# A change to a kernel

A Trainium2 kernel in raw Bass. Each change is traced through the code before it is run; then its result is given, and at the end why.

## The inputs

From the reference program:

~~~python
D_MODEL = 2048
BATCH = 1
SEQ = 256
DEPTH = 1
CHUNK = 64
MIX_WIDTH = D_MODEL
GLA_HEADS = 4
GLA_DV = MIX_WIDTH // 2 // GLA_HEADS
GLA_DK = GLA_DV // 2
GLA_GATE_RANK = 16
GLA_TAU = 16.0
RET_HEADS = 4
RET_DV = MIX_WIDTH // 2 // RET_HEADS
RET_DK = RET_DV
ROPE_BASE = 10000.0
PEER_HEADS = 8
PEER_NKEYS = 128
PEER_N = PEER_NKEYS * PEER_NKEYS
PEER_QDIM = 256
PEER_TOPK = 16
PEER_TOKEN_BLOCK = 128
LN_EPS = 1e-5
DEEPNORM_ALPHA = (2 * DEPTH) ** 0.25
DEEPNORM_BETA = (8 * DEPTH) ** -0.25
PROJ_SIZES = (GLA_HEADS * GLA_DK, GLA_HEADS * GLA_DK, GLA_HEADS * GLA_DV, GLA_HEADS * GLA_DV, GLA_GATE_RANK,
              RET_HEADS * RET_DK, RET_HEADS * RET_DK, RET_HEADS * RET_DV, RET_HEADS * RET_DV)
PROJ_COLS = sum(PROJ_SIZES)
VALUE_SLOTS = (2, 7)
kernel_name = "hybrid_gla_retention_peer_block"
_drawn_inputs = setup_inputs
def setup_inputs(seed: int = 0) -> dict:
    key = jax.random.key(seed)
    ks = jax.random.split(key, 16)
    f32 = jnp.float32
    def nrm(k, shape, scale):
        return jax.random.normal(k, shape, f32) * scale
    col_scale = jnp.concatenate([jnp.full((n,), DEEPNORM_BETA if i in VALUE_SLOTS else 1.0, f32)
                                 for i, n in enumerate(PROJ_SIZES)])
    return {
        "x": nrm(ks[0], (BATCH, SEQ, D_MODEL), 1.0),
        "w_in": nrm(ks[1], (DEPTH, D_MODEL, PROJ_COLS), D_MODEL ** -0.5) * col_scale,
        "w_gla_gate_up": nrm(ks[2], (DEPTH, GLA_GATE_RANK, GLA_HEADS * GLA_DK), GLA_GATE_RANK ** -0.5),
        "b_gla_gate": nrm(ks[3], (DEPTH, GLA_HEADS * GLA_DK), 0.1),
        "gla_norm_g": 1.0 + nrm(ks[4], (DEPTH, GLA_HEADS * GLA_DV), 0.02),
        "ret_norm_g": 1.0 + nrm(ks[5], (DEPTH, RET_HEADS * RET_DV), 0.02),
        "w_out": nrm(ks[6], (DEPTH, MIX_WIDTH, D_MODEL), MIX_WIDTH ** -0.5 * DEEPNORM_BETA),
        "ln1_g": 1.0 + nrm(ks[7], (DEPTH, D_MODEL), 0.02),
        "ln1_b": nrm(ks[8], (DEPTH, D_MODEL), 0.02),
        "w_peer_q": nrm(ks[9], (DEPTH, D_MODEL, PEER_HEADS * PEER_QDIM), D_MODEL ** -0.5),
        "peer_subkeys": nrm(ks[10], (DEPTH, PEER_HEADS, 2, PEER_NKEYS, PEER_QDIM // 2), (PEER_QDIM // 2) ** -0.5),
        "peer_u": nrm(ks[11], (DEPTH, PEER_N, D_MODEL), D_MODEL ** -0.5),
        "peer_v": nrm(ks[12], (DEPTH, PEER_N, D_MODEL), DEEPNORM_BETA),
        "ln2_g": 1.0 + nrm(ks[13], (DEPTH, D_MODEL), 0.02),
        "ln2_b": nrm(ks[14], (DEPTH, D_MODEL), 0.02),
    }
def setup_inputs(seed=0):
    import zlib
    import numpy as np
    out = dict(_drawn_inputs(seed))
    spreads = {}
    factors = {'gla_norm_g': 3.24, 'ret_norm_g': 3.302, 'ln2_g': 2.781, 'ln2_b': 2.788}
    for name, (base, spread) in spreads.items():
        noise = np.random.default_rng([zlib.crc32(name.encode()), seed]).standard_normal(out[name].shape)
        drawn = base * np.exp(spread * noise) if base else spread * noise
        out[name] = jnp.asarray(drawn.astype(out[name].dtype))
    for name, factor in factors.items():
        out[name] = (out[name] * factor).astype(out[name].dtype)
    return out
~~~

## The kernel

This version passes the check below. Parts that the changes do not touch are left out, as marked.

~~~python
import numpy as np
from contextlib import ExitStack
import concourse.bass as bass
from concourse import mybir
F32 = mybir.dt.float32
F32R = mybir.dt.float32r
U32 = mybir.dt.uint32
ALU = mybir.AluOpType
ACT = mybir.ActivationFunctionType
AX = mybir.AxisListType
P = 128
T, D = 256, 2048
TT, KT = T // P, D // P
# ... lines 14 to 16 left out
RH, RDK, RDV = 4, 256, 256
RANK = 16
PH, NK, TOPK = 8, 128, 16
COL = 512
EPS = 1e-5
ALPHA = 2 ** 0.25
LOW = -3.0e38
GQ, GV, GLR = 0, 1024, 3072
RQ, RV = GLR + RANK, GLR + RANK + 2048
U_PICK, U_TURN, U_SPREAD = 25, 51, 64
FAR = 768
S_CHUNK, S_FIRST = (5, 4), 2
S_PAIR = sum(S_CHUNK)
# ... lines 30 to 35 stand in the diff
A_END, V_END, B_END, O_END, Q_END = 6, 10, 14, 18, 22
STEPS = 8
VRING = 8
LEAD = 3
RING, HI_RING = 8, 4
LEVELS = 6
LOG_GAMMA = np.log(1.0 - 2.0 ** (-5.0 - np.arange(RH, dtype=np.float32))).astype(np.float32)
KEEP = {"ident": P, "iota": P}
MIX = {"cos": T, "sin": T, "scan": T, "masks": (LEVELS + 1) * P, "decay": 3 * RH * P}
def constants():
    c = {}
    c["ident"] = np.eye(P, dtype=np.float32)
# ... lines 48 to 57 left out
    scale = np.float32(RDK ** -0.5)
    tiles = lambda g: [np.where(m // CH <= n // CH, np.exp(g * np.abs(m - n).astype(np.float32)), 0) * scale] * 2 + \
        [np.exp(g * (P + n - m).astype(np.float32)) * scale]
# ... lines 61 to 65 left out
def build(nc, x, w_in, w_up, b_gate, gla_g, ret_g, w_out, ln1_g, ln1_b, w_q, subkeys, peer_u, peer_v,
          ln2_g, ln2_b, keep_c, mix_c, out):
    ctx = ExitStack()
    with ctx:
        sem = lambda name: ctx.enter_context(nc.semaphore(name))
        base = -(-nc.sbuf_base // 64) * 64
        K = 1024
        def at(name, off, shape, dt=F32):
            return nc.alloc_sbuf_tensor_at(name, shape, dt, offset=base + off)
        BIG, HT, WRK, CST = 0, 128 * K, 160 * K, 200 * K
        act_w = at("act_w", BIG, [P, 2, T // 4, P // 2, 4])
        xT = at("xT", HT, [P, 2, KT, T], F32R)
        xT_hi, xT_lo = xT[:, 0], xT[:, 1]
        raw = at("raw", BIG, [P, RING, 2 * COL])
        w_lo = at("w_lo", BIG, [P, RING, 2 * COL], F32R)
        w_hi = at("w_hi", BIG + 32 * K, [P, HI_RING, 2 * COL], F32R)
# ... lines 82 to 91 left out
        small = at("small", CST + 6656, [P, 200])
# ... lines 93 to 102 left out
        ln_rows = at("ln_rows", CST + 5632, [P, 2, KT])
# ... lines 104 to 106 left out
        n_perm = at("n_perm", BIG + 80 * K, [P, TT, D])
        qT = at("qT", BIG + 64 * K, [P, 2 * PH, T])
        sk_raw = at("sk_raw", BIG + 96 * K, [P, 2 * PH, P])
        skT = at("skT", BIG + 104 * K, [P, 2 * PH, P])
# ... lines 111 to 144 left out
        sp_gate = at("sp_gate", CST + 5632, [P, P])
# ... lines 146 to 163 left out
        ident = cols(keepc, KEEP, "ident")
        iota = cols(keepc, KEEP, "iota")
        mc = lambda name: cols(mixc, MIX, name)
        bias4 = small[:, 0:4]
        stat6 = small[:, 8:8 + 96].rearrange("p (n s) -> p n s", s=6)
        mv = small[:, 104:136].rearrange("p (n s) -> p n s", s=2)
        rstd = small[:, 136:152]
        power = small[:, 152:168]
        var16 = small[:, 168:184]
        last_e = small[:, 184:200]
        shift = small[:, 184:186]
        gmax = small[:, 184:200]
# ... lines 176 to 179 left out
        ps = ctx.enter_context(nc.psum_tensor("ps", [P, 8, 512], F32))
        def bank(i, n=1):
            return ps[:, i:i + n, :].rearrange("p a b -> p (a b)")
# ... lines 183 to 188 left out
            return row.rearrange("p (q t) -> p q t", t=4)
        def u_bank(i):
            return bank((0, 1, 7)[i % 3])
        def slot(j, f):
            return (4 * j + f) % UR
        keep_in, mix_in, glrw_in, wup_in = sem("keep_in"), sem("mix_in"), sem("glrw_in"), sem("wup_in")
        wup_zero, glr_half = sem("wup_zero"), sem("glr_half")
        x_in = [sem(f"x_in{i}") for i in range(4)]
        x_half, raw_half, hi_half, lo_half = sem("x_half"), sem("raw_half"), sem("hi_half"), sem("lo_half")
# ... lines 198 to 203 stand in the diff
        far_sb, lvl_free, o_mm, o_norm = sem("far_sb"), sem("lvl_free"), sem("o_mm"), sem("o_norm")
        rot_done, rs_mm, ra_done, ro_mm, ro_norm = (sem(n) for n in ("rot_done", "rs_mm", "ra_done", "ro_mm", "ro_norm"))
        sig_done, stat_done, rstd_done, gains_in = (sem(n) for n in ("sig_done", "stat_done", "rstd_done", "gains_in"))
        x2_in, ln1_in, y_half, h1_out, h1_in, h1_made = (sem(n) for n in ("x2_in", "ln1_in", "y_half", "h1_out", "h1_in", "h1_made"))
        ln1_rows_in = sem("ln1_rows_in")
        n_block = sem("n_block")
        busy_rows = sem("busy_rows")
        sk_in, sk_mm, sk_sb, score_mm, score_sb = (sem(n) for n in ("sk_in", "sk_mm", "sk_sb", "score_mm", "score_sb"))
        soft_d, soft_e, ijg_done, ijg_mm, ijg_sb = (sem(n) for n in ("soft_d", "soft_e", "ijg_done", "ijg_mm", "ijg_sb"))
        u_in = [sem(f"u_in{s}") for s in range(3)]
        ut_done, uhi_done, ulo_done, uparts_free, gelu_done, gelu_free = (
            sem(n) for n in ("ut_done", "uhi_done", "ulo_done", "uparts_free", "gelu_done", "gelu_free"))
        cross_done, u_sum = sem("cross_done"), sem("u_sum")
        iota_done, ones_done, hot_done, spread_mm, spread_free = sem("iota_done"), sem("ones_done"), sem("hot_done"), sem("spread_mm"), sem("spread_free")
        v_in = [sem(f"v_in{i}") for i in range(4)]
        v_hi_done, m_hi_done, v_lo_done, v_free, sum_done = sem("v_hi_done"), sem("m_hi_done"), sem("v_lo_done"), sem("v_free"), sem("sum_done")
        tok_in, picks_done, picks_out, picks_in, gate_in = (sem(n) for n in ("tok_in", "picks_done", "picks_out", "picks_in", "gate_in"))
        near_out, far_done = sem("near_out"), sem("far_done")
        far_out = [sem(f"far_out{s}") for s in range(2)]
        act_in = [sem(f"act_in{s}") for s in range(2)]
        row_in = [sem(f"row_in{s}") for s in range(S_SLOTS)]
        row_added, far_added = sem("row_added"), sem("far_added")
        last_in, y_done, y_pool, out_done = sem("last_in"), sem("y_done"), sem("y_pool"), sem("out_done")
        v_late, late_hi, late_lo, bank_read, gain_ps, shift_ps, shift_done, n_done = (sem(n) for n in ("v_late", "late_hi", "late_lo", "bank_read", "gain_ps", "shift_ps", "shift_done", "n_done"))
        ln_stat, ln_rstd = sem("ln_stat"), sem("ln_rstd")
        win = w_in[0]
        w_rows = lambda w, k: w[2 * k * P:2 * (k + 1) * P, :].rearrange("(k p) n -> p k n", p=P)
        wq_rows = w_q[0].rearrange("(q f l) n -> q l f n", q=4, f=KT)
        u_rows = peer_u[0].rearrange("(i b l) (q d) -> i q l b d", b=4, l=32, q=4)
        v_rows = peer_v[0].rearrange("(i j) d -> i j d", j=P)
        def raw_count(g):
            return 16 * (g + 1) if not isinstance(g, int) or g < O_END else 16 * O_END + 64 * (g + 1 - O_END)
        def used(g, k=STEPS - 1):
            return RING + STEPS * g + k + 1
        def freed(g):
            return g + 1 if g < A_END - 2 else g + 1 - (A_END - 2)
        block = ctx.enter_context(nc.Block())
        @block.sync
        def _(sp):
            def load_step(g, k, w, col):
                sp.wait_ge(step_free, STEPS * g + k + 1)
                sp.dma_start(raw[:, k, :].rearrange("p (k n) -> p k n", k=2), w_rows(w, k)[:, :, bass.ds(col, COL)]).then_inc(raw_in[k], 16)
            def load(g, w, col):
                for k in range(STEPS):
                    load_step(g, k, w, col)
            sp.sem_inc(step_free, RING)
# ... lines 250 to 271 left out
            for g in range(A_END, B_END):
                half, first = divmod(g - A_END, 4)
                load(g, win, (GV if first < 2 else RV) + 2 * COL * half + COL * (first % 2))
                if g == V_END + 1:
                    sp.wait_ge(ro_mm, RH)
                    sp.dma_start(x_again[:], x[0].rearrange("(a p) d -> p a d", p=P)).then_inc(x2_in, 16)
                    with nc.allow_non_contiguous_dma(reason="2 x 2048 values, one channel a partition"):
                        for n, w in enumerate((ln1_g, ln1_b)):
                            for q in range(4):
                                sp.dma_start(ln_rows[32 * q:32 * q + 32, n, :], w[0].rearrange("(q f l) -> q l f", q=4, f=KT)[q]).then_inc(ln1_in, 16)
# ... lines 282 to 293 left out
            sp.wait_ge(acc_free, freed(B_END + 1))
            sp.dma_start(sk_raw[:], subkeys[0].rearrange("h s k d -> k (h s) d")).then_inc(sk_in, 16)
            for g in range(O_END, Q_END):
                col = (g - O_END) * COL
                for k in range(STEPS):
                    sp.wait_ge(step_free, STEPS * g + k + 1)
# ... lines 300 to 306 left out
            sp.wait_ge(tr_lo, 24)
# ... lines 308 to 336 left out
            def load_v(i, s, freed=None, halves=range(2)):
                for h in halves:
                    if freed is not None:
                        sp.wait_ge(v_free, freed + 2 * s + h + 1)
# ... lines 341 to 375 left out
                for s in range(4 if ii < P // 4 - 1 else 2):
                    load_v(ii * 4 + s, s, ii * 8)
                if ii == LN2_TURN:
                    sp.wait_ge(far_added, 1)
                    for h in range(2):
                        sp.dma_start(ln2g_sb[:, half_row(h)], ln2_g[0:1, half_row(h)].to_broadcast([P, HALF])).then_inc(last_in, 16)
            def store(a, b, done, n):
                c = slice(b * COL, (b + 1) * COL)
                sp.wait_ge(done, n)
                sp.dma_start(out[0, a * P:(a + 1) * P, c], h1_again[:, a, c]).then_inc(out_done, 16)
# ... lines 386 to 405 stand in the diff
        def _(act):
            def hi_steps(g, ks):
                for k in ks:
                    act.wait_ge(raw_in[k], raw_count(g))
                    act.wait_ge(step_free, used(g, k - HI_RING))
                    act.activation(w_hi[:, k % HI_RING, :], raw[:, k, :], ACT.Copy).then_inc(hi_done, 1)
            def evac_n(g, dst, tile):
                act.wait_ge(step_free, used(g))
                act.activation(dst[:, tile:tile + 4, :], bank(2 * (g % 2), 2).rearrange("p (a b) -> p a b", a=4), ACT.Copy).then_inc(acc_free, 1)
            def evac_t(g):
                act.wait_ge(step_free, used(g))
                act.activation(proj_v[:, :, (g - A_END) * COL:(g - A_END + 1) * COL], ps[:, 2 * (g % 2):2 * (g % 2) + 2, :], ACT.Copy).then_inc(acc_free, 1)
            def gate(g):
                act.wait_ge(step_free, used(g))
                if g > V_END:
                    act.wait_ge(acc_free, freed(g + 1))
                act.activation(sig[:], ps[:, 2 * (g % 2):2 * (g % 2) + 2, :], ACT.Sigmoid).then_inc(sig_done, 1)
            def level_exp(l):
# ... lines 424 to 428 left out
                act.activation(lvl_x, lvl_e[:].rearrange("p h t -> p (h t)"), ACT.Exp, scale=-1.0).then_inc(lvl_exp, 1)
            def later_turns(g, use, lead=LEAD):
                for k in range(4, STEPS):
                    hi_steps(g, (k,))
                    act_turn(act, use, k - 4 + lead)
                for c in range(4 + lead, 8):
                    act_turn(act, use, c)
            act.dma_start(keepc[:], keep_c[:, 0:2 * P]).then_inc(keep_in, 16)
            act.wait_ge(raw_half, 16)
            act.activation(w_hi[:, 0, 0:COL], raw[:, 0, 0:COL], ACT.Copy).then_inc(hi_half, 1)
            act_turn(act, 0, 0)
            act.wait_ge(raw_in[0], 16)
            act.activation(w_hi[:, 0, COL:2 * COL], raw[:, 0, COL:2 * COL], ACT.Copy).then_inc(hi_done, 1)
            hi_steps(0, (1,))
            act_turn(act, 0, 1)
            hi_steps(0, (2,))
            act_turn(act, 0, 2)
            hi_steps(0, (3,))
            later_turns(0, 0, lead=3)
            act.wait_ge(glrw_in, 16)
            act.activation(glr_both[:], glr_raw[:], ACT.Copy).then_inc(glrw_hi, 1)
            hi_steps(1, range(4))
            evac_n(0, proj_n, 0)
            hi_steps(1, (4,))
            act.wait_ge(glr_done, 1)
            act.activation(glr_x[0:STACK, :], bank(4)[0:STACK, T:2 * T], ACT.Copy).then_inc(glr_half, 1)
            hi_steps(1, (5, 6))
            act.wait_ge(logit_done, 1)
            act.wait_ge(wup_in, 48)
            for h in range(GH):
                act.activation(lvl_e[:, h, :], bank(5, 2)[:, h * T:(h + 1) * T], ACT.Abs, bias=bias4[:, h:h + 1])
            act.drain()
            hi_steps(1, (7,))
            act.activation(lvl_q[:], lvl_e[:], ACT.Exp, scale=-1.0)
            act.drain()
            act.activation(lvl_k[:], lvl_q[:], ACT.Ln, bias=1.0).then_inc(logsig_act, 1)
            hi_steps(2, range(4))
            evac_n(1, proj_n, 4)
            hi_steps(2, (4, 5))
# ... lines 468 to 471 left out
            hi_steps(2, (6, 7))
            hi_steps(3, range(STEPS))
            for g in range(4, A_END + 1):
                hi_steps(g, (0,))
                level_exp(2 * g - 8)
                hi_steps(g, (1, 2, 3, 4))
                level_exp(2 * g - 7)
                hi_steps(g, (5, 6, 7))
            for g in range(A_END + 1, B_END):
                hi_steps(g, range(4))
                evac_t(g - 1) if g <= V_END else gate(g - 1)
                hi_steps(g, range(4, STEPS))
            for c in range(3):
                act_turn(act, 1, c)
                hi_steps(B_END, (c,))
            act_turn(act, 1, 3)
            gate(B_END - 1)
            for c in range(4, 8):
                hi_steps(B_END, (c - 1,))
                act_turn(act, 1, c)
# ... lines 492 to 503 stand in the diff
                act_scaled_turn(act, k)
            def evac_scores(n):
                if n == 0:
                    act.wait_ge(h1_made, TT)
                act.wait_ge(score_mm, n + 1)
                act.activation(scores[:, :, 4 * n:4 * n + 4, :].rearrange("p a r k -> p a (r k)"), ps[:, 4 + 2 * (n % 2):6 + 2 * (n % 2), :], ACT.Copy).then_inc(score_sb, 1)
            for g in range(O_END + 1, Q_END):
                hi_steps(g, (0,))
                if g > O_END + 1:
                    evac_scores(g - O_END - 2)
                hi_steps(g, (1, 2, 3))
                evac_n(g - 1, qT, 4 * (g - 1 - O_END))
                hi_steps(g, range(4, STEPS))
            evac_scores(2)
            def u_high(ii, j, fs):
                for f in fs:
                    act.wait_ge(ut_done, ii * 24 + 4 * j + f + 1)
                    act.activation(u_hi[:, slot(j, f), :], u_t[:, slot(j, f), :], ACT.Copy).then_inc(uhi_done, 1)
            def cross(ii, j, late):
                act.wait_ge(uparts_free, ii * 24 + 4 * j + UR + 4)
                act.activation(cross_sb[late][:], u_bank(j)[:, T:2 * T], ACT.Copy).then_inc(cross_done, 1)
# ... lines 525 to 537 left out
            def ones(n):
                act.activation(act_w[:, 1, 4 * n:4 * n + 4].rearrange("p q (a i) t -> p (q a) (i t)", i=P // 4), iota.unsqueeze(1).to_broadcast([P, 8, P]),
                               ACT.Copy, bias=1.0, scale=0.0).then_inc(ones_done, 1)
            u_high(0, 0, range(4))
            u_high(0, 1, (0, 1))
            evac_n(Q_END - 1, qT, 4 * (Q_END - 1 - O_END))
# ... lines 544 to 548 left out
            act.activation(iota_ps, iota, ACT.Copy).then_inc(iota_done, 1)
# ... lines 550 to 557 left out
            for i in range(U_TURN // 6 * 6, U_SPREAD + 2):
                u_tile(i // 6, i % 6, 1)
                if i == U_TURN + 1:
                    act.wait_ge(ijg_mm, 1)
                    act.activation(pick_i[:], bank(4)[:, 0:T], ACT.Copy).then_inc(ijg_sb, 1)
# ... lines 563 to 584 left out
            def v_first(s):
                act.wait_ge(v_in[s], 32)
                act.wait_ge(uparts_free, UR + 4 * (P - 1) + 2 * s + 1)
                act.activation(v_hi[:, 2 * s, :], v_raw[:, 2 * s, :], ACT.Copy).then_inc(v_hi_done, 1)
                act.wait_ge(spread_free, P - U_SPREAD)
                act.activation(by_four(m_hi[:, s, :]), tile_w(0, s), ACT.Copy).then_inc(m_hi_done, 1)
# ... lines 591 to 594 left out
                act.activation(v_hi[:, 2 * s + 1, :], v_raw[:, 2 * s + 1, :], ACT.Copy).then_inc(v_hi_done, 1)
            def m_high(dst, i, half, done):
                act.activation(by_four(dst), tile_w(half, i - P // 2 * half), ACT.Copy).then_inc(done, 1)
            def v_high(ii, s, half):
                act.wait_ge(v_in[s], ii * 32 + 32)
                act.wait_ge(v_free, ii * 8 + 2 * s + 5)
                act.activation(v_hi[:, 2 * (s % 2), :], v_raw[:, 2 * s, :], ACT.Copy).then_inc(v_hi_done, 1)
                act.wait_ge(v_free, ii * 8 + 2 * s + 6)
                m_high(m_hi[:, s % 2, :], ii * 4 + s, half, m_hi_done)
                act.activation(v_hi[:, 2 * (s % 2) + 1, :], v_raw[:, 2 * s + 1, :], ACT.Copy).then_inc(v_hi_done, 1)
            def v_high_late(t):
                act.wait_ge(v_late, 64)
                for h in range(2):
                    act.activation(v_hi_late[:, 2 * t + h, :], v_late_raw[:, 2 * t + h, :], ACT.Copy).then_inc(late_hi, 1)
# ... lines 609 to 628 left out
            for s in range(2):
                act.wait_ge(v_in[s], P // 4 * 32)
                act.activation(v_hi_end[:, 2 * s, :], v_raw[:, 2 * s, :], ACT.Copy).then_inc(v_hi_done, 1)
                m_high(m_hi4[:, s, :], P - 4 + s, 1, m_hi_done)
            for s in range(2):
                act.activation(v_hi_end[:, 2 * s + 1, :], v_raw[:, 2 * s + 1, :], ACT.Copy).then_inc(v_hi_done, 1)
            def last_scaled(a, b, n):
                act.wait_ge(shift_done, n)
                act.activation(h1_again[:, a, b * COL:(b + 1) * COL], h1_again[:, a, b * COL:(b + 1) * COL], ACT.Identity,
                               bias=shift[:, a:a + 1], scale=rstd[:, a:a + 1]).then_inc(n_done, 1)
            act.wait_ge(last_in, 64)
            for b in range(4):
                act.wait_ge(bank_read, b + 1)
                act.activation(bank(b), ln2g_sb[:, b * COL:(b + 1) * COL], ACT.Copy).then_inc(gain_ps, 1)
            for b in (2, 3):
                last_scaled(0, b, 1)
            for b in range(3):
                act.wait_ge(bank_read, 5 + b)
                act.activation(bank(4 + b), ln2b_sb[:, b * COL:(b + 1) * COL], ACT.Copy).then_inc(shift_ps, 1)
# ... lines 648 to 651 left out
        def norm_apply(dve, o, gain, shift, a, done):
            dve.scalar_tensor_tensor(o, o, mv[:, a, 0:1], gain, ALU.subtract, ALU.mult)
            dve.drain()
            dve.scalar_tensor_tensor(o, o, rstd[:, a:a + 1], shift, ALU.mult, ALU.add).then_inc(done, 1)
        def part(row, f0, n):
            return row.rearrange("p (q f l) -> p q f l", q=4, f=KT)[:, :, f0:f0 + n, :]
        def turn_lo(dve, use, c):
            dve.wait_ge(tr_hi, use * 8 + c + 1)
            sl = slice(2 * c, 2 * c + 2)
            dve.tensor_tensor(xT_lo[:, sl, :].rearrange("p a b -> p (a b)"), bank(4 + c % 4),
                              xT_hi[:, sl, :].rearrange("p a b -> p (a b)").bitcast(F32), ALU.subtract).then_inc(tr_lo, 1)
        @block.vector
        def _(dve):
            def w_low(k, done):
                dve.tensor_tensor(w_lo[:, k, 0:COL], raw[:, k, 0:COL], w_hi[:, k, 0:COL].bitcast(F32), ALU.subtract).then_inc(done, 1)
# ... lines 667 to 679 left out
            dve.tensor_tensor(glrT[0:STACK, :], bank(4)[0:STACK, 0:T], glr_x[0:STACK, :], ALU.add).then_inc(glrT_done, 1)
# ... lines 681 to 697 left out
            dve.wait_ge(acc_free, 2 + 2)
# ... lines 699 to 726 left out
            def rotate(g):
                dve.wait_ge(step_free, used(g))
# ... lines 729 to 738 left out
                dve.tensor_tensor(dst[:, :, 1, :], t2, rot_tmp[:, :, 1, :], ALU.add).then_inc(rot_done, 1)
            x4 = lvl_x.rearrange("p (h t) -> p h t", h=GH)
            for l in range(LEVELS):
                m = CH >> (l + 1)
                blocks = lambda t: t[:].rearrange("p h (c n) -> p (h c) n", n=2 * m)
# ... lines 744 to 746 left out
                dve.tensor_tensor(blocks(lvl_e), bb, bb[:, :, m - 1:m].to_broadcast([P, GH * T // (2 * m), 2 * m]), ALU.subtract).then_inc(lvl_diff, 1)
# ... lines 748 to 778 left out
            dve.scalar_tensor_tensor(v4, v4, EPS, mva[:, :, 0:4, 1], ALU.add, ALU.add).then_inc(stat_done, 1)
# ... lines 780 to 784 left out
            def ret_norm():
# ... lines 786 to 789 left out
                dve.tensor_scalar(pairs(var16)[:, :, 4:8], mva[:, :, 4:8, 1], EPS, None, ALU.add).then_inc(stat_done, 1)
# ... lines 791 to 796 left out
            def mix_block(n):
                g = V_END + n
                z = ps[:, 2 * (g % 2):2 * (g % 2) + 2, :]
# ... lines 800 to 803 left out
                for h in (2 * n, 2 * n + 1):
                    c = slice(h * GDV, (h + 1) * GDV)
# ... lines 806 to 808 left out
                ins.then_inc(acc_free, 1)
# ... lines 810 to 818 left out
            for g in range(B_END, O_END - 1):
                c = slice((g - B_END) * COL, (g - B_END + 1) * COL)
                dve.wait_ge(step_free, used(g))
                dve.scalar_tensor_tensor(y_sb[:, :, c], x_again[:, :, c], float(ALPHA),
                                         ps[:, 2 * (g % 2):2 * (g % 2) + 2, :], ALU.mult, ALU.add).then_inc(acc_free, 1)
                dve.drain()
                stat_block(dve, y_sb, g - B_END)
            def y_last(a):
                g, c = O_END - 1, slice(3 * COL, 4 * COL)
                ins = dve.scalar_tensor_tensor(y_sb[:, a, c], x_again[:, a, c], float(ALPHA), ps[:, 2 * (g % 2) + a, :], ALU.mult, ALU.add)
                if a:
                    ins.then_inc(acc_free, 1)
                dve.drain()
                dve.bn_stats(stat6[:, 4 * a + 3, :], y_sb[:, a, c])
                dve.drain()
                dve.bn_aggr(mv[:, a, :], stat6[:, 4 * a:4 * a + 4, :])
                dve.drain()
                dve.tensor_scalar(var16[:, a:a + 1], mv[:, a:a + 1, 1], EPS, None, ALU.add).then_inc(ln_stat, 1)
            in_perm = lambda row, f0, n: row.rearrange("p (f q l) -> p q f l", f=KT, q=4)[:, :, f0:f0 + n, :]
            def ln1_block(f0, n, a):
                dve.wait_ge(ln_rstd, 1 + a)
                dve.tensor_scalar(in_perm(n_perm[:, a, :], f0, n), part(y_sb[:, a, :], f0, n), mv[:, a, 0:1], rstd[:, a:a + 1],
# ... lines 841 to 859 stand in the diff
            for a in range(TT):
                dve.tensor_tensor(part(h1_rows[:, a, :], 0, KT), in_perm(n_perm[:, a, :], 0, KT), part(ln1g_sb[:], 0, KT), ALU.mult)
            dve.drain()
            for a in range(TT):
                dve.tensor_tensor(h1_rows[:, a, :], h1_rows[:, a, :], ln1b_sb[:], ALU.add).then_inc(h1_made, 1)
            def u_quarter(ii, j, f, three=False):
                s = j % 3 if three else j % 2
                if f == 0:
                    if three:
                        before = 2 * (ii - 1) + j // 3 + 3 * (s < 2)
# ... lines 870 to 877 left out
            def route_best(stage, part):
# ... lines 879 to 892 left out
                elif stage == 3:
# ... lines 894 to 897 left out
                    for n in sums:
                        h = n % PH
                        dve.tensor_tensor(cand[:, n, :].rearrange("p (a b) -> p a b", a=TOPK),
                                          v[:, h, 0, :].unsqueeze(2).to_broadcast([P, TOPK, TOPK]),
                                          v[:, h, 1, :].unsqueeze(1).to_broadcast([P, TOPK, TOPK]), ALU.add)
# ... lines 903 to 924 left out
            def route_pick(s, a, stage, part):
# ... lines 926 to 935 left out
                else:
                    dve.tensor_reduce(ijg[:, s, a, h0 * TOPK:(h0 + 4) * TOPK], pick, AX.X, ALU.add).then_inc(ijg_done, 1)
# ... lines 938 to 951 left out
            def u_add(ii, j, late=0):
                dve.wait_ge(cross_done, ii * 6 + j + 1)
                z = u_bank(j)[:, 0:T]
                dve.tensor_tensor(z, z, cross_sb[late][:], ALU.add).then_inc(u_sum, 1)
# ... lines 956 to 971 left out
            def place_picks():
                i, j = ijg[:, 0, 1, :], ijg[:, 1, 1, :]
                near, far, later = (pick_tmp[:, n, :] for n in range(3))
# ... lines 975 to 988 left out
                dve.tensor_tensor(pick_at[:, 0, :], far, near, ALU.add).then_inc(picks_done, 1)
# ... lines 990 to 1055 left out
            def row_add(n, j):
# ... lines 1057 to 1061 left out
                dve.scalar_tensor_tensor(far_sum[:], sp_rows[:, c, :], sp_w[:, slice(k, k + 1) if isinstance(n, int) else bass.ds(k, 1)], far_sum[:],
                                         ALU.mult, ALU.add).then_inc(row_added, 1)
# ... lines 1064 to 1092 left out
            dve.wait_ge(gate_in, 16)
# ... lines 1094 to 1102 left out
            for s in range(4):
                v_low(P // 4 - 2, s, 1, added=[(S_PAIRS, s)] if s < P - S_PAIRS * S_PAIR else ())
                if s == 1:
# ... lines 1106 to 1108 left out
                    dve.scalar_tensor_tensor(far, far, float(ALPHA), far_sum[:], ALU.mult, ALU.add).then_inc(far_added, 1)
# ... lines 1110 to 1121 left out
            def last_bank(a, b):
                c = slice(b * COL, (b + 1) * COL)
                if (a, b) != (1, 3):
# ... lines 1125 to 1127 left out
                    dve.scalar_tensor_tensor(o, o, float(ALPHA), bank(4 * a + b)[:, 0:n], ALU.mult, ALU.add).then_inc(bank_read, 1)
                dve.drain()
                dve.bn_stats(stat6[:, 4 * a + b, :], h1_again[:, a, c])
            def last_moments(a):
# ... lines 1132 to 1134 left out
                dve.tensor_scalar(var16[:, a:a + 1], mv[:, a:a + 1, 1], EPS, None, ALU.add).then_inc(ln_stat, 1)
# ... lines 1136 to 1138 left out
            def last_apply(a, b):
                c = slice(b * COL, (b + 1) * COL)
# ... lines 1141 to 1160 left out
        def _(pool):
            def lo_steps(g, ks):
                for k in ks:
                    pool.wait_ge(hi_done, STEPS * g + k + 1)
                    pool.tensor_tensor(w_lo[:, k, :], raw[:, k, :], w_hi[:, k % HI_RING, :].bitcast(F32), ALU.subtract).then_inc(lo_done, 1)
            def ln_power(n, c):
                pool.wait_ge(ln_stat, n)
                pool.tensor_tensor(rstd[:, c], var16[:, c], power[:, c], ALU.pow).then_inc(ln_rstd, 1)
# ... lines 1169 to 1172 left out
            for k in range(2):
                pool.wait_ge(hi_done, k + 1)
                pool.tensor_tensor(w_lo[:, k, COL:2 * COL], raw[:, k, COL:2 * COL], w_hi[:, k, COL:2 * COL].bitcast(F32), ALU.subtract).then_inc(lo_done, 1)
            lo_steps(0, range(2, STEPS))
            with pool.Fori(1, V_END) as g:
                lo_steps(g, range(STEPS))
            lo_steps(V_END, range(2))
            head_power(0)
            lo_steps(V_END, range(2, STEPS))
            lo_steps(V_END + 1, range(STEPS))
            lo_steps(V_END + 2, range(2))
            head_power(1)
# ... lines 1185 to 1194 stand in the diff
            def u_low(ii, n):
                r = n % UR
                pool.wait_ge(uhi_done, ii * 24 + n + 1)
                pool.tensor_tensor(u_lo[:, r, :], u_t[:, r, :], u_hi[:, r, :].bitcast(F32), ALU.subtract).then_inc(ulo_done, 1)
            with pool.Fori(0, P // 6) as ii:
                for n in range(24):
                    u_low(ii, n)
            for n in range(8):
                u_low(P // 6, n)
# ... lines 1204 to 1227 left out
            pool.dma_start(sp_gate[:], gate_dram).then_inc(gate_in, 16)
            for k in range(S_PAIR):
                act_gather(k)
            for k in range(S_SLOTS, P):
                row_gather(k)
                if k - S_SLOTS + S_PAIR < P:
                    act_gather(k - S_SLOTS + S_PAIR)
            def last_gain(a, b, n):
                o, c = h1_again[:, a, b * COL:(b + 1) * COL], slice(b * COL, (b + 1) * COL)
                pool.wait_ge(n_done, n)
                pool.tensor_tensor(o, o, ln2g_sb[:, c], ALU.mult)
            def last_add(a, b):
# ... lines 1240 to 1250 stand in the diff
        @block.tensor
        def _(pe):
            by_tile = lambda s, a, k: s[:, a, k * P:(k + 1) * P]
            def turn(src, use, c, ready, n):
                q = use * 8 + c
                pe.wait_ge(ready, n)
                if c >= 4:
                    pe.wait_ge(tr_lo, q - 3)
                for k in range(2):
                    for a in range(TT):
                        o = (k * TT + a) * P
                        ins = pe.transpose(bank(4 + c % 4)[:, o:o + P], by_tile(src, a, 2 * c + k), ident)
                ins.then_inc(tr_done, 1)
            def three(o, lh, ll, rh, rl, start, stop, lint=False):
                pe.matmul(o, lh, rh, start=start, stop=False, skip_group_check=lint)
                pe.matmul(o, lh, rl, start=False, stop=False, skip_group_check=lint)
                return pe.matmul(o, ll, rh, start=False, stop=stop, skip_group_check=lint)
            def acc_wait(g):
                if A_END - 2 <= g < A_END + 2:
                    pe.wait_ge(rot_done, g - (A_END - 2) + 1)
                else:
                    pe.wait_ge(acc_free, freed(g))
            def steps_n(g, ks=range(STEPS), between=None):
                for k in ks:
                    if k == 0:
                        acc_wait(g)
                    if g == 0 and k < 2:
                        pe.wait_ge(lo_half, k + 1)
                    else:
                        pe.wait_ge(lo_done, STEPS * g + k + 1)
                    for kt in (2 * k, 2 * k + 1):
                        if between and kt % 2:
                            between()
                        if g == 0 and k < 2 and kt % 2:
                            pe.wait_ge(lo_done, k + 1)
                        for n in range(4):
                            c = slice(kt % 2 * COL + n * P, kt % 2 * COL + (n + 1) * P)
                            o = ps[:, 2 * (g % 2) + n // 2, (n % 2) * T:(n % 2 + 1) * T]
                            ins = three(o, w_hi[:, k % HI_RING, c], w_lo[:, k, c], xT_hi[:, kt, :], xT_lo[:, kt, :],
                                        kt == 0 and n % 2 == 0, kt == KT - 1, lint=True)
                    ins.then_inc(step_free, 1)
            def steps_t(g, ks=range(STEPS)):
                for k in ks:
                    if k == 0:
                        acc_wait(g)
                    pe.wait_ge(lo_done, STEPS * g + k + 1)
                    for kt in (2 * k, 2 * k + 1):
                        c = slice(kt % 2 * COL, (kt % 2 + 1) * COL)
                        for a in range(TT):
                            t = slice(a * P, (a + 1) * P)
# ... lines 1301 to 1314 stand in the diff
                    pe.matmul(o, operand[:, 0:P], operand, start=True, stop=True)
            pe.wait_ge(busy_rows, 1)
            keep_busy(bank(7)[:, 0:T], hot_j[:, 0:2, :].rearrange("p a b -> p (a b)"), 4)
            pe.wait_ge(keep_in, 16)
            ready = lambda c: (x_in[c // 2] if c else x_half, 16)
            turn(x_sb, 0, 0, *ready(0))
            for k in range(STEPS):
                pe.wait_ge(tr_lo, k + 1)
                if k < 2:
                    steps_n(0, (k,), between=lambda: turn(x_sb, 0, k + 1, *ready(k + 1)))
                else:
                    steps_n(0, (k,))
                if 0 < k < 6:
                    turn(x_sb, 0, k + 2, *ready(k + 2))
            pe.wait_ge(glrw_lo, 1)
            for kt in range(KT):
                ins = pe.matmul(bank(4), glr_both[:, kt, :], xT[:, :, kt, :], start=kt == 0, stop=kt == KT - 1)
            ins.then_inc(glr_done, 1)
            steps_n(1, range(3))
# ... lines 1334 to 1338 left out
            steps_n(1, range(3, STEPS))
            steps_n(2)
# ... lines 1341 to 1363 left out
            for n in range(LEVELS + 1):
                steps = steps_n if 3 + n // 2 < A_END else steps_t
# ... lines 1366 to 1388 left out
            steps_t(A_END + 1)
            steps_t(A_END + 2, range(4))
# ... lines 1391 to 1393 left out
            steps_t(A_END + 2, range(4, STEPS))
            steps_t(A_END + 3, range(1))
            gla_out(2)
            gla_out(3)
            steps_t(A_END + 3, range(1, 6))
# ... lines 1399 to 1403 left out
            steps_t(A_END + 3, range(6, STEPS))
            steps_t(V_END, range(4))
# ... lines 1406 to 1408 left out
            steps_t(V_END, range(4, STEPS))
            steps_t(V_END + 1, range(1))
            ret_out(2)
            ret_out(3)
            steps_t(V_END + 1, range(1, STEPS))
            steps_t(V_END + 2)
            mixed = lambda c: (acc_free, freed(V_END + c // 2 + 2))
            steps_t(B_END - 1, range(3))
            pe.wait_ge(ro_norm, RH)
            for c in range(4):
                steps_t(B_END - 1, (c + 3,))
                turn(o_sb, 1, c, *mixed(c))
            steps_t(B_END - 1, (7,))
            for k in range(STEPS):
                pe.wait_ge(tr_lo, 8 + k + 1)
                steps_t(B_END, (k,))
                if k < 4:
                    turn(o_sb, 1, k + 4, *mixed(k + 4))
# ... lines 1427 to 1436 stand in the diff
                    if a:
# ... lines 1438 to 1452 stand in the diff
                    pe.wait_ge(score_sb, n - 1)
                for a in range(TT):
                    for k in range(4):
                        r = 4 * n + k
                        ins = pe.matmul(bank(4 + 2 * (n % 2) + a)[:, k * NK:(k + 1) * NK], qT[:, r, a * P:(a + 1) * P], skT[:, r, :], start=True, stop=True)
                ins.then_inc(score_mm, 1)
            pe.sem_inc(uparts_free, UR)
            for g in range(O_END + 1, Q_END):
                steps_n(g, range(4))
                if g == O_END + 1:
                    pe.wait_ge(tr_lo, 24)
                query_scores(g - O_END - 1)
                steps_n(g, range(4, STEPS))
# ... lines 1466 to 1472 left out
            def u_tile(ii, j, begun=True, spreads=False, first=False, weighed=True):
# ... lines 1474 to 1479 left out
                for f in range(4):
# ... lines 1481 to 1484 left out
                    for k in range(4):
                        c = slice(k * P, (k + 1) * P)
                        kt = 4 * f + k
                        pe.matmul(acc, u_hi[:, r, c], xT[:, :, kt, :], start=kt == 0, stop=False)
                        ins = pe.matmul(acc[:, 0:T], u_lo[:, r, c], xT_hi[:, kt, :], start=False, stop=kt == KT - 1)
# ... lines 1490 to 1579 left out
~~~

## The check

Each version is built for the chip and then run in the instruction-level simulator with its race detector on. The run must end, and the outputs must be finite and agree with the reference within bounds. A version can fail by a data race, a semaphore race, a deadlock, NaN or inf, wrong values, a read of memory that it has not written, or a refusal by the build. The simulator fills memory that was never written with NaN and refuses most reads of bytes that still belong to an earlier tile. The race detector takes semaphore waits and drains, with what follows from them, as order. Queue order serves between TensorE's matmuls and transposes, except in the row-tile case below; on another engine it does not order a compute instruction's write after an earlier compute instruction's read, whatever the distance. It also counts as data races, when nothing orders them, two engines on one PSUM bank and 32-partition quadrant, reads included; two matmuls from different row tiles of one tiling mode into one bank and quadrant; and two Pool instructions in which different Q7 cores both read or both write the same 16 partitions, the cores being counted from each operand's start partition. A wait on an engine's compute instruction covers its earlier compute instructions. Most reads of SBUF or PSUM bytes last written under another tensor's name are refused, padding included.

## Change 1, to the kernel above

~~~diff
--- before.py
+++ after.py
@@ -30,6 +30,8 @@
 S_SLOTS = S_CHUNK[0]
 S_PAIRS = P // S_PAIR
 LN2_TURN = P // 4 - 1
+LN1_SPLIT = 4
+SK_BANKS = (0, 1, 6, 7)
 UR = 6
 U_UNROLL = 72
 U_TWO = 48
@@ -198,6 +200,7 @@
         raw_in = [sem(f"raw_in{i}") for i in range(RING)]
         step_free, hi_done, lo_done, acc_free = sem("step_free"), sem("hi_done"), sem("lo_done"), sem("acc_free")
         tr_done, tr_hi, tr_lo = sem("tr_done"), sem("tr_hi"), sem("tr_lo")
+        n_turned, n_scaled = sem("n_turned"), sem("n_scaled")
         glrw_hi, glrw_lo, glr_done, glrT_done, logit_done = (sem(n) for n in ("glrw_hi", "glrw_lo", "glr_done", "glrT_done", "logit_done"))
         logsig_act, b_done, decay_act, decay_d, decay_done = (sem(n) for n in ("logsig_act", "b_done", "decay_act", "decay_d", "decay_done"))
         lvl_diff, lvl_exp, lvl_ready, lvl_mm, lvl_acc = (sem(n) for n in ("lvl_diff", "lvl_exp", "lvl_ready", "lvl_mm", "lvl_acc"))
@@ -386,20 +389,23 @@
             for b in range(2):
                 store(0, b, y_done, b + 1)
             store(0, 2, y_pool, 1)
+            store(0, 3, y_pool, 2)
             for b in range(2):
                 store(1, b, y_done, 3 + b)
-            store(0, 3, y_pool, 2)
+            store(1, 3, y_pool, 3)
             store(1, 2, y_done, 5)
-            store(1, 3, y_pool, 3)
             sp.wait_ge(out_done, 16 * TT * 4)
         def act_turn(act, use, c):
             act.wait_ge(tr_done, use * 8 + c + 1)
             act.activation(xT_hi[:, 2 * c:2 * c + 2, :].rearrange("p a b -> p (a b)"), bank(4 + c % 4), ACT.Copy).then_inc(tr_hi, 1)
-        def act_scaled_turn(act, c):
+        def act_scaled(act, c, tokens):
+            for k in range(2):
+                z, kt = bank(4 + c % 4)[:, k * T:(k + 1) * T][:, tokens], 2 * c + k
+                ins = act.activation(z, z, ACT.Identity, bias=ln_rows[:, 1, kt:kt + 1], scale=ln_rows[:, 0, kt:kt + 1])
+            return ins
+        def act_scaled_turn(act, c, tokens=slice(0, T)):
             act.wait_ge(tr_done, 16 + c + 1)
-            for k in range(2):
-                z, kt = bank(4 + c % 4)[:, k * T:(k + 1) * T], 2 * c + k
-                act.activation(z, z, ACT.Identity, bias=ln_rows[:, 1, kt:kt + 1], scale=ln_rows[:, 0, kt:kt + 1])
+            act_scaled(act, c, tokens)
             act.drain()
             act.activation(xT_hi[:, 2 * c:2 * c + 2, :].rearrange("p a b -> p (a b)"), bank(4 + c % 4), ACT.Copy).then_inc(tr_hi, 1)
         @block.scalar
@@ -492,12 +498,17 @@
             hi_steps(B_END, (7,))
             for g in range(B_END + 1, O_END):
                 hi_steps(g, range(STEPS))
-            hi_steps(O_END, range(4))
+            hi_steps(O_END, range(3))
+            act.wait_ge(ln1_in, 128)
+            act.wait_ge(n_turned, 1)
+            act_scaled(act, 0, slice(0, P)).then_inc(n_scaled, 1)
             for c in range(4):
                 act.wait_ge(sk_mm, c + 1)
-                act.activation(skT[:, 4 * c:4 * c + 4, :].rearrange("p a b -> p (a b)"), bank(4 + c), ACT.Copy).then_inc(sk_sb, 1)
-            act.wait_ge(ln1_in, 128)
-            for c in range(4):
+                act.activation(skT[:, 4 * c:4 * c + 4, :].rearrange("p a b -> p (a b)"), bank(SK_BANKS[c]), ACT.Copy).then_inc(sk_sb, 1)
+            act_scaled_turn(act, 0, slice(P, T))
+            act_scaled_turn(act, 1)
+            hi_steps(O_END, (3,))
+            for c in range(2, 4):
                 act_scaled_turn(act, c)
             for k in range(4, STEPS):
                 hi_steps(O_END, (k,))
@@ -841,19 +852,17 @@
                                   ALU.subtract, ALU.mult).then_inc(n_block, 1)
             dve.wait_ge(y_half, 1)
             y_last(0)
+            for f0 in range(0, KT, 4):
+                ln1_block(f0, 4, 0)
             dve.wait_ge(step_free, used(O_END - 1))
             y_last(1)
-            for c in range(2):
-                for a in range(TT):
-                    ln1_block(2 * c, 2, a)
-            for a in range(TT):
-                ln1_block(4, 4, a)
+            ln1_block(0, 2, 1)
+            ln1_block(2, 2, 1)
+            ln1_block(4, 4, 1)
             turn_lo(dve, 2, 0)
-            for a in range(TT):
-                ln1_block(8, 4, a)
+            ln1_block(8, 4, 1)
             turn_lo(dve, 2, 1)
-            for a in range(TT):
-                ln1_block(12, 4, a)
+            ln1_block(12, 4, 1)
             for c in range(2, 8):
                 turn_lo(dve, 2, c)
             dve.wait_ge(ln1_rows_in, 64)
@@ -1185,10 +1194,10 @@
             lo_steps(V_END + 2, range(2, STEPS))
             with pool.Fori(B_END - 1, O_END) as g:
                 lo_steps(g, range(STEPS))
+            ln_power(1, slice(0, 1))
             lo_steps(O_END, range(2))
-            for a in range(TT):
-                ln_power(1 + a, slice(a, a + 1))
-            pool.wait_ge(n_block, 10)
+            ln_power(2, slice(1, 2))
+            pool.wait_ge(n_block, 7)
             lo_steps(O_END, range(2, STEPS))
             with pool.Fori(O_END + 1, Q_END) as g:
                 lo_steps(g, range(STEPS))
@@ -1240,11 +1249,16 @@
                 o, c = h1_again[:, a, b * COL:(b + 1) * COL], slice(b * COL, (b + 1) * COL)
                 pool.drain()
                 pool.tensor_tensor(o, o, ln2b_sb[:, c], ALU.add).then_inc(y_pool, 1)
+            unread, old = small[:, 196:197], sp_gate[:, 0:1]
+            pool.wait_ge(gate_in, 16)
+            pool.tensor_tensor(unread, old, old, ALU.mult)
+            pool.drain()
+            pool.tensor_tensor(unread, old, old, ALU.add)
             ln_power(3, slice(0, 1))
             last_gain(0, 2, 1)
-            ln_power(4, slice(1, 2))
             last_add(0, 2)
             last_gain(0, 3, 2)
+            ln_power(4, slice(1, 2))
             last_add(0, 3)
             last_gain(1, 3, 3)
             last_add(1, 3)
@@ -1301,14 +1315,6 @@
                             ins = three(ps[:, 2 * (g % 2) + a, :], xT_hi[:, kt, t], xT_lo[:, kt, t], w_hi[:, k % HI_RING, c], w_lo[:, k, c],
                                         kt == 0, kt == KT - 1)
                     ins.then_inc(step_free, 1)
-            def turned_group(g, steps, src, use, ready, lead=LEAD):
-                for c in range(lead):
-                    turn(src, use, c, *ready(c))
-                for k in range(STEPS):
-                    pe.wait_ge(tr_lo, 8 * use + k + 1)
-                    steps(g, (k,))
-                    if k + lead < 8:
-                        turn(src, use, k + lead, *ready(k + lead))
             pe.sem_inc(acc_free, 2)
             def keep_busy(o, operand, n):
                 for _ in range(n):
@@ -1427,10 +1433,11 @@
             for g in range(B_END + 1, O_END - 1):
                 steps_t(g)
             g = O_END - 1
-            steps_t(g, range(STEPS - 2))
-            pe.wait_ge(lo_done, STEPS * g + STEPS)
+            steps_t(g, range(LN1_SPLIT))
             for a in range(TT):
-                for k in (STEPS - 2, STEPS - 1):
+                for k in range(LN1_SPLIT, STEPS):
+                    if a == 0:
+                        pe.wait_ge(lo_done, STEPS * g + k + 1)
                     for kt in (2 * k, 2 * k + 1):
                         c, t = slice(kt % 2 * COL, (kt % 2 + 1) * COL), slice(a * P, (a + 1) * P)
                         ins = three(ps[:, 2 * (g % 2) + a, :], xT_hi[:, kt, t], xT_lo[:, kt, t], w_hi[:, k % HI_RING, c], w_lo[:, k, c], False, kt == KT - 1)
@@ -1438,15 +1445,50 @@
                         ins.then_inc(step_free, 1)
                 if a == 0:
                     ins.then_inc(y_half, 1)
+            def turn_tokens(c, a, blocks):
+                pe.wait_ge(n_block, blocks)
+                for k in range(2):
+                    o = (k * TT + a) * P
+                    ins = pe.transpose(bank(4 + c % 4)[:, o:o + P], by_tile(n_perm, a, 2 * c + k), ident)
+                return ins
+            turn_tokens(0, 0, 1).then_inc(n_turned, 1)
+            turn_tokens(1, 0, 1)
             pe.wait_ge(sk_in, 16)
+            pe.wait_ge(acc_free, freed(O_END))
             for c in range(4):
                 for k in range(4):
-                    ins = pe.transpose(bank(4 + c)[:, k * P:(k + 1) * P], sk_raw[:, 4 * c + k, :], ident)
+                    ins = pe.transpose(bank(SK_BANKS[c])[:, k * P:(k + 1) * P], sk_raw[:, 4 * c + k, :], ident)
                 ins.then_inc(sk_mm, 1)
-            pe.wait_ge(acc_free, freed(O_END))
-            keep_busy(bank(0)[:, 0:T], xT_hi[:, KT - 1, :], 8)
             pe.wait_ge(sk_sb, 4)
-            turned_group(O_END, steps_n, n_perm, 2, lambda c: (n_block, 2 * c + 2 if c < 2 else 2 * (c // 2) + 4), lead=4)
+            turn_tokens(2, 0, 2)
+            turn_tokens(3, 0, 2)
+            pe.wait_ge(n_scaled, 1)
+            for c in range(4):
+                turn_tokens(c, 1, (5, 6, 7, 7)[c]).then_inc(tr_done, 1)
+            def first_step(g):
+                acc_wait(g)
+                pe.wait_ge(lo_done, STEPS * g + 1)
+                pe.wait_ge(tr_hi, 16 + 1)
+                out = lambda n: ps[:, 2 * (g % 2) + n // 2, (n % 2) * T:(n % 2 + 1) * T]
+                w = lambda t, kt, n: t[:, 0, kt * COL + n * P:kt * COL + (n + 1) * P]
+                for kt in range(2):
+                    for n in range(4):
+                        pe.matmul(out(n), w(w_hi, kt, n), xT_hi[:, kt, :], start=kt == 0 and n % 2 == 0, stop=False, skip_group_check=True)
+                    for n in range(4):
+                        pe.matmul(out(n), w(w_lo, kt, n), xT_hi[:, kt, :], start=False, stop=False, skip_group_check=True)
+                pe.wait_ge(tr_lo, 16 + 1)
+                for kt in range(2):
+                    for n in range(4):
+                        ins = pe.matmul(out(n), w(w_hi, kt, n), xT_lo[:, kt, :], start=False, stop=False, skip_group_check=True)
+                ins.then_inc(step_free, 1)
+            later = lambda c: turn(n_perm, 2, c, n_block, (8, 8, 9, 9)[c - 4])
+            first_step(O_END)
+            later(4)
+            for k in range(1, STEPS):
+                pe.wait_ge(tr_lo, 16 + k + 1)
+                steps_n(O_END, (k,))
+                if k < 4:
+                    later(k + 4)
             def query_scores(n):
                 pe.wait_ge(acc_free, freed(O_END + n + 2))
                 if n >= 2:
~~~

### Trace

1. The diff, in order.
   - Constants `LN1_SPLIT = 4` and `SK_BANKS = (0, 1, 6, 7)`.
   - New semaphores `n_turned`, `n_scaled`.
   - SP stores: order of the `y_pool` and `y_done` stores.
   - ACT: `act_scaled` is split out with a token slice; at `O_END` the order of hi steps, bank 4 scaling, skT copies and turns changes.
   - DVE: `ln1_block` for a=0 moves ahead of `y_last(1)`, and the blocks are recut.
   - Pool: `ln_power(1)` moves earlier, the `n_block` wait falls from 10 to 7, two dummy ops go on `small[:, 196:197]`, and `ln_power(4)` moves later.
   - PE: `turned_group` is removed, the last y group splits at step 4, `turn_tokens` and `first_step` are new, sk transposes go to banks 0, 1, 6, 7, and the `keep_busy` call on bank 0 is dropped.

2. Stores. `last_add` runs as (0,2), (0,3), (1,3), giving `y_pool` 1, 2, 3; SP waits exactly 1, 2, 3 for those tiles. `y_done` still goes 1, 2, 3, 4, 5. Eight stores give 128 = `16 * TT * 4`. Closed.

3. Split y group, g=17, banks 2 and 3. Can steps 4..7 stay resident over two passes with `HI_RING` 4? They sit in w_hi slots 0..3. ACT fills slot 0 with step 4 after `used(17, 0)` = 8+136+1 = 145, which step 0 in `steps_t(g, range(4))` provides. Step (18,0) into slot 0 needs `used(18, -4)` = 149, which is step (17,4) of the a=1 pass, since `if a:` guards the increment. So both passes read intact weights. Raw reload of (18,k) needs 145+k, the same step's release. `lo_done` is awaited per k in the a=0 pass, covering a=1. `y_half` fires at the last a=0 matmul; `y_last(0)` then reads bank 2 while PE writes bank 3.

4. Is there a cycle over `ln_power(1)`? Pool reaches it after lo steps of g=17, waits `ln_stat` 1 from `y_last(0)`, which needs only the a=0 pass. The a=1 pass needs nothing more of Pool. DVE's four a=0 blocks wait `ln_rstd` 1, then `step_free` 152, then `y_last(1)` gives `ln_stat` 2. Pool first does lo steps (18,0) and (18,1), whose hi steps need 149 and 150 from the a=1 pass. Then `ln_power(2)` releases the a=1 blocks. No cycle.

5. Do the a=0 blocks, now before `y_last(1)`, hurt it? They write `n_perm[:, 0]`, BIG+80K to 88K; they read y_sb row 0, mv and rstd column 0. `y_last(1)` touches row 1, bank 3, `mv[:, 1]`, `var16[:, 1]`. The placement of x_again and y_sb is in left-out lines, so an overlap with n_perm cannot be examined; no printed line shows one.

6. `n_block` counts. Blocks 1..4 are a=0, kt 0-3, 4-7, 8-11, 12-15; 5 and 6 are a=1 kt 0-1 and 2-3; 7 is kt 4-7; 8 is kt 8-11; 9 is kt 12-15. `turn_tokens` waits 1, 1, 2, 2 for a=0 and (5, 6, 7, 7) for a=1: right. `later` waits (8, 8, 9, 9) for c=4..7: right. Pool's 7 is reached before DVE's first `turn_lo(2, 0)`, so Pool cannot hold the turns.

7. Bank 4. PE enters after `tr_lo` 16, so use-1 readers are done. `turn_tokens(0, 0, 1)` writes columns 0:128 and 256:384 and signals `n_turned`. ACT scales those same slices (k*256, tokens 0:P) and signals `n_scaled` on the second; a wait on it covers the first. PE meanwhile writes bank 5, then 0, 1, 6, 7, and returns to bank 4 only past `n_scaled` 1. Could the second transpose spoil the scaled half? The Trainium skill's PSUM page says a `first_mm` write clears written-bits over the bank, not data, so the half stays. ACT then scales P:T, drains and copies the whole bank. Values match.

8. sk banks. Banks 0 and 1 belonged to g=16, whose DVE evacuation is `freed(18)` = 15, now awaited before the transposes. Banks 6 and 7 are free since `tr_lo` 16. ACT copies from `SK_BANKS[c]`; PE waits `sk_sb` 4 before `turn_tokens(2, 0, 2)` on bank 6 and before `first_step` on banks 0 and 1. ACT reads one bank while PE fills the next, never the same.

9. Order between ACT and PE. ACT: hi (18,0..2), `n_turned`, `n_scaled`, four sk copies, turns 0 and 1, hi 3, turns 2 and 3. PE: two turns, sk, `sk_sb`, the rest to `tr_done` 20. Hi 3 needs `used(18, -1)` = 152, done at the end of g=17. Then hi 4 needs 153, the increment of `first_step`, which needs `lo_done` 145, `tr_hi` 17 and `tr_lo` 17. `later(4)` waits `tr_lo` 17 for bank 4; k=3 issues `later(7)` after `tr_lo` 20; step 7 needs `tr_lo` 24, from c=7, whose hi step 7 needs step 3's release. Runs through.

10. `first_step` arithmetic. For kt 0, n 0 and n 2 start banks 0 and 1; n 1 and n 3 find cleared bits and overwrite their columns. Then lo×hi and hi×lo accumulate: the three products of `three`. Slices `kt*COL + n*P` of slot 0 match `steps_n`. `stop` comes at step 7, kt 15. Group checks are skipped as in `steps_n`.

11. xT overwrite: ACT writes xT_hi for use 2 after `tr_done` 17, which PE raises behind every group-17 matmul; `turn_lo` follows `tr_hi`. The removed `keep_busy` read of xT takes no needed wait with it. ln_rows is read after `ln1_in` 128 = 8 DMAs × 16.

12. Pool dummies. `sp_gate[:, 0:1]` is written by Pool's own DMA and awaited with `gate_in` 16, under its own name. SBUF operands of [P, 1] on Pool are legal, and a drain separates the two writes. Is column 196 still live? It lies in `last_e` and `gmax`; `shift` is 184:186 only. gmax's readers are in left-out routing lines; those precede the picks and the gates that Pool's gather depends on, as far as printed names show. Nothing printed reads 196 later.

13. Moved `ln_power(4)`: `last_gain(0, 3, 2)` needs `n_done` 2, which ACT makes from `shift_done` 1, tile 0 only. `last_gain(1, 3, 3)` comes after `ln_power(4)`. No cycle.

14. Nothing printed fails. The riskiest access is the second transpose set into bank 4 beside ACT's in-place scaling, closed by `pe.wait_ge(n_scaled, 1)`. The residue is hidden placement of x_again or sp_gate's neighbours. The forecast is a pass.

Verdict before the run: it passes the check (chance of passing: 86 in 100).

### Result

The version passed the check. It also gave the right result on a Trainium2 chip.

## Why change 1 passed

A near version failed with a data race:

~~~text
PsumBankConflict: PSUM bank conflict (core 0): PE WRITE(ps) and the earlier Activation WRITE(ps) both use PSUM bank 4, partitions 0-31, and nothing orders them: the earlier instruction is Activation instruction #203 and engine PE is only synchronized with Activation instructions through #201.
Prior Instruction I-1884 : ACT Activation out=[dt.float32@ps_set+2304:[[4096, 128], [1, 128]]] in=[dt.float32@ps_set+2304:[[4096, 128], [1, 128]], dt.float32@ln_rows_78_set+17:[[32, 128], [1, 1]], dt.float32@ln_rows_78_set+1:[[32, 128], [1, 1]], 0] func=ActivationFunctionType.Identity 
[cut]
~~~

From that version to this one (the hunks that bear on the fault; one other is left out):

~~~diff
--- before.py
+++ after.py
@@ -201,5 +201,5 @@
         step_free, hi_done, lo_done, acc_free = sem("step_free"), sem("hi_done"), sem("lo_done"), sem("acc_free")
         tr_done, tr_hi, tr_lo = sem("tr_done"), sem("tr_hi"), sem("tr_lo")
-        n_turned = sem("n_turned")
+        n_turned, n_scaled = sem("n_turned"), sem("n_scaled")
         glrw_hi, glrw_lo, glr_done, glrT_done, logit_done = (sem(n) for n in ("glrw_hi", "glrw_lo", "glr_done", "glrT_done", "logit_done"))
         logsig_act, b_done, decay_act, decay_d, decay_done = (sem(n) for n in ("logsig_act", "b_done", "decay_act", "decay_d", "decay_done"))
@@ -402,5 +402,6 @@
             for k in range(2):
                 z, kt = bank(4 + c % 4)[:, k * T:(k + 1) * T][:, tokens], 2 * c + k
-                act.activation(z, z, ACT.Identity, bias=ln_rows[:, 1, kt:kt + 1], scale=ln_rows[:, 0, kt:kt + 1])
+                ins = act.activation(z, z, ACT.Identity, bias=ln_rows[:, 1, kt:kt + 1], scale=ln_rows[:, 0, kt:kt + 1])
+            return ins
         def act_scaled_turn(act, c, tokens=slice(0, T)):
             act.wait_ge(tr_done, 16 + c + 1)
@@ -499,10 +500,10 @@
                 hi_steps(g, range(STEPS))
             hi_steps(O_END, range(3))
+            act.wait_ge(ln1_in, 128)
+            act.wait_ge(n_turned, 1)
+            act_scaled(act, 0, slice(0, P)).then_inc(n_scaled, 1)
             for c in range(4):
                 act.wait_ge(sk_mm, c + 1)
                 act.activation(skT[:, 4 * c:4 * c + 4, :].rearrange("p a b -> p (a b)"), bank(SK_BANKS[c]), ACT.Copy).then_inc(sk_sb, 1)
-            act.wait_ge(ln1_in, 128)
-            act.wait_ge(n_turned, 1)
-            act_scaled(act, 0, slice(0, P))
             act_scaled_turn(act, 0, slice(P, T))
             act_scaled_turn(act, 1)
@@ -1459,7 +1454,14 @@
             turn_tokens(0, 0, 1).then_inc(n_turned, 1)
             turn_tokens(1, 0, 1)
+            pe.wait_ge(sk_in, 16)
+            pe.wait_ge(acc_free, freed(O_END))
+            for c in range(4):
+                for k in range(4):
+                    ins = pe.transpose(bank(SK_BANKS[c])[:, k * P:(k + 1) * P], sk_raw[:, 4 * c + k, :], ident)
+                ins.then_inc(sk_mm, 1)
             pe.wait_ge(sk_sb, 4)
             turn_tokens(2, 0, 2)
             turn_tokens(3, 0, 2)
+            pe.wait_ge(n_scaled, 1)
             for c in range(4):
                 turn_tokens(c, 1, (5, 6, 7, 7)[c]).then_inc(tr_done, 1)
~~~

The tightest place is bank 4. PE fills the a=0 half of it, ACT scales that half in place, and PE then writes the a=1 half while bank and quadrants stay the same. `pe.wait_ge(n_scaled, 1)`, paired with `act_scaled(act, 0, slice(0, P)).then_inc(n_scaled, 1)`, puts PE's second visit after the scaling.

The scaling also now precedes the skT copies on ACT. Under the check's rule that a wait on an engine's compute instruction covers its earlier compute instructions, `pe.wait_ge(sk_sb, 4)` covers it too.

In the near version the scaling stood after those copies and raised nothing. The message's write starts at ps+2304 = 4·512 + 256, 128 wide, with `ln_rows` offsets 17 and 1: kt=1, tokens 0 to 127, the second scaling of `act_scaled(act, 0, slice(0, P))`. PE was synchronized through #201, likely the last skT copy, while the scaling is #203. The PE instruction is cut off; likely it is a transpose of `turn_tokens(0, 1, 5)`.

The deciding rule is in the check and the message: two engines on one bank and quadrant need an order, disjoint columns or not. The Trainium skill's PSUM page says the hardware raises a collision error there. The near version on a chip: not run.

The trace in hindsight. Step 7 decided it: it named the second visit to bank 4 and closed it with `n_scaled`, the lines that the near version lacks. It did not mention that `sk_sb` 4 now covers the scaling as well.



Recounted: 145, 149, 152 and 153 for `step_free`, 15 for `freed(O_END)`, blocks 5, 6, 7, 7 and 8, 8, 9, 9, `tr_lo` 17, 20 and 24.

Step 5 (placement of `x_again` and `y_sb`) and step 12 (readers of `gmax`) rested on left-out lines; the simulator's pass settles both for the check, and the chip run gave the right result.

To carry over. When a half-bank of PSUM is scaled in place between two sets of PE writes, check that semaphore waits and drains, with what follows from them, put PE after the scaling, for example a PE wait on the scaling itself or on a later compute instruction of that engine, directly or through another engine that has waited on it; a wait on an earlier one does not cover it, even if the columns are disjoint.
